# A change to a kernel

A Trainium2 kernel in raw Bass. Each change is traced through the code before it is run; then its result is given, and at the end why.

## The inputs

From the reference program:

~~~python
D_MODEL = 1024
BATCH = 1
SEQ = 512
DEPTH = 1
CTX_LEN = 256
GRID_W = 64
D_MIX = D_MODEL
RW_WIDTH = D_MIX // 2
RW_HEAD = 64
RW_HEADS = RW_WIDTH // RW_HEAD
DECAY_LORA = 64
AAA_LORA = 64
MLA_WIDTH = D_MIX - RW_WIDTH
MLA_HEADS = 8
QK_NOPE = 64
QK_ROPE = 32
QK_DIM = QK_NOPE + QK_ROPE
V_HEAD = MLA_WIDTH // MLA_HEADS
Q_LORA = 384
KV_LORA = 256
AXIS_DIM = QK_ROPE // 2
ROPE_THETA = 10000.0
Q_BLOCK = 128
NORM_EPS = 1e-6
LNX_EPS = 64e-5
ATTN_SCALE = QK_DIM ** -0.5
N_SHIFT = 3 * RW_WIDTH + 2 * DECAY_LORA + 2 * AAA_LORA
MLA_LAT = Q_LORA + KV_LORA + QK_ROPE
D_IN = N_SHIFT + RW_WIDTH + MLA_LAT + MLA_WIDTH
SPLITS = (N_SHIFT, N_SHIFT + RW_WIDTH, N_SHIFT + RW_WIDTH + MLA_LAT)
DEPTH_2 = 4
N_MIXERS = 3
HEAD_DIM = 64
MIX_WIDTH = D_MODEL
A_HEADS = 16
A_KV_HEADS = 4
A_GROUP = A_HEADS // A_KV_HEADS
A_IN = A_HEADS * HEAD_DIM + 2 * A_KV_HEADS * HEAD_DIM + MIX_WIDTH
B_HEADS = MIX_WIDTH // HEAD_DIM
WIN_H = 8
WIN_W = 16
C_HEADS = MIX_WIDTH // (2 * HEAD_DIM)
def setup_inputs(seed=0):
    out = dict(first_inputs(seed))
    for name, value in second_inputs(seed + 1).items():
        if name != "x":
            out[name + "_2"] = value
    return out
def setup_inputs(seed=0):
    import zlib
    import numpy as np
    out = dict(_drawn_inputs(seed))
    spreads = {}
    factors = {'ada_b': 3.98,
     'norm_g': 3.642,
     'rw_w2': 8.0,
     'rw_a0': 8.0,
     'rw_kk': 7.687,
     'rw_ka': 8.0,
     'rw_lnx_g': 8.0,
     'rw_lnx_b': 8.0,
     'mla_q_norm_g': 8.0,
     'mla_kv_norm_g': 8.0,
     'mla_w_uq': 4.961,
     'norm_g_2': 8.0,
     'ada_b_2': 7.901,
     'a_q_g_2': 8.0,
     'a_k_g_2': 8.0,
     'b_q_g_2': 8.0,
     'b_k_g_2': 8.0,
     'b_rpb_2': 8.0,
     'c_q_g_2': 8.0,
     'c_k_g_2': 8.0,
     'c_lam_q1_2': 64.0,
     'c_lam_k1_2': 64.0,
     'c_lam_q2_2': 7.788,
     'c_lam_k2_2': 22.007,
     'c_subln_g_2': 8.0}
    for name, (base, spread) in spreads.items():
        noise = np.random.default_rng([zlib.crc32(name.encode()), seed]).standard_normal(out[name].shape)
        drawn = base * np.exp(spread * noise) if base else spread * noise
        out[name] = jnp.asarray(drawn.astype(out[name].dtype))
    for name, factor in factors.items():
        out[name] = (out[name] * factor).astype(out[name].dtype)
    return out
~~~

## The kernel

This version passes the check below. Parts that the changes do not touch are left out, as marked.

~~~python
import math
from dataclasses import dataclass
from contextlib import ExitStack, contextmanager
import numpy as np
import concourse.bass as bass
from concourse import mybir
F32 = mybir.dt.float32
ALU = mybir.AluOpType
ACT = mybir.ActivationFunctionType
AX = mybir.AxisListType.X
P = 128
D = 1024
KT = D // P
SEQ, CTX = 512, 256
XT, CT = SEQ // P, CTX // P
NT = XT + CT
TOK = SEQ + CTX
GRID = 64
EPS = 1e-6
WCOLS = 512
# ... lines 21 to 23 left out
CH = 64
# ... lines 25 to 28 left out
Q_LORA, KV_LORA, QK_ROPE, QK_NOPE = 384, 256, 32, 64
# ... lines 30 to 93 left out
class Counter:
    def __init__(self, sem):
        self.sem, self.base, self.count = sem, 0, 0
    def tick(self, n=1):
        self.count += n
        return self.sem, n
    def now(self):
        return self.sem, self.count
    def at(self, n):
        return self.sem, self.base + n
class Weights:
# ... lines 105 to 109 left out
        self.through = []
# ... lines 111 to 134 left out
    def get(self, eng, again=None):
        n = self.next if again is None else again
        if again is None:
            self.next += 1
        _, rows, width = self.chunks[n]
        eng.wait_ge(self.loaded[n % self.SLOTS].sem, 16 * (n // self.SLOTS + 1))
        return self.slots[n % self.SLOTS][:, 0:rows * width].rearrange("p (k n) -> p k n", k=rows)
# ... lines 142 to 152 left out
    def counter(self, name):
        if name not in self.counters:
            self.counters[name] = Counter(self.stack.enter_context(self.nc.semaphore(name)))
        return self.counters[name]
# ... lines 157 to 231 left out
def mod_operations(pr, dve, w, sums, step, done, parts, block):
    silu = pr.silu_c[:, 16 * block:16 * block + 16].rearrange("p (v k) -> p v k", v=2)
    last = {}
    for k, v in sorted((k, v) for v, ks in parts for k in ks):
# ... lines 236 to 242 left out
        done += 1
        last[v] = done
# ... lines 245 to 251 left out
def mod_operands(pr, dve, silu_w, pick, block, step, chunks=1):
# ... lines 253 to 259 left out
    at = 2 * (chunks - 1 - c)
# ... lines 261 to 269 left out
        last = pe.matmul(ps[:, n * f:n * f + n], rows[:, P * f:P * f + P], pick[:, :], start=True, stop=True)
# ... lines 271 to 276 left out
def begin_stage(pr, out_t, bias_col, g_col):
    multiplied, copied, turned, operands = (pr.counter(s) for s in (
# ... lines 279 to 282 left out
    with pr.stage() as (block, local):
# ... lines 284 to 293 left out
        def _(pe):
# ... lines 295 to 303 left out
            def row_sums(c):
                w = pr.weights.get(pe)
# ... lines 306 to 311 left out
            def columns(c):
                pe.wait_ge(*copied.at(c + 1))
                mod_columns(pe, sums(c), rows[:, c % 2, :], pick).then_inc(*turned.tick())
# ... lines 315 to 328 left out
        def _(act):
            def square_of(i):
                if i == 0:
                    act.wait_ge(*pr.counter("x_loaded").now())
                if i == XT:
                    act.wait_ge(*pr.counter("fn_loaded").now())
# ... lines 335 to 342 left out
            def copy_rows(c):
                act.wait_ge(*multiplied.at(c + 1))
                if c >= 2:
                    act.wait_ge(*turned.at(c - 1))
# ... lines 347 to 355 left out
            for h in range(2):
# ... lines 357 to 360 left out
                for f in (4 * h + 2, 4 * h + 3):
                    for v, cols in enumerate((slice(0, SEQ), slice(SEQ, TOK))):
# ... lines 363 to 365 left out
        def _(pool):
            pool.memset(power[:, :], -0.5).then_inc(*chained.tick())
            for i in range(NT):
                c = slice(i, i + 1)
# ... lines 370 to 374 left out
        def _(dve):
# ... lines 376 to 389 left out
            for h in range(2):
                fs, gs = slice(4 * h, 4 * h + 4), slice(8 + 4 * h, 12 + 4 * h)
                dve.wait_ge(*turned.at(3 + h))
# ... lines 393 to 409 left out
                for f in (4 * h, 4 * h + 1):
                    for v, cols in enumerate((slice(0, SEQ), slice(SEQ, TOK))):
# ... lines 412 to 422 left out
def layer_in_stage(pr, layer, kind, ctx_out, q_t, k_t, v_s, z_s, follow=None):
# ... lines 424 to 427 left out
    rope = kind != "B"
# ... lines 429 to 432 left out
    for c, ck in enumerate(chunk_kinds):
        part = seen.get(ck, 0)
# ... lines 435 to 438 left out
    turns = [i for i, u in enumerate(units) if u[1] in ("q", "k", "kv")]
    turn_no = {u: i for i, u in enumerate(turns)}
    pairs = [(units[2 * g][0], units[2 * g][3] // 2) for g in range(n // 2)]
    plain = sum(c == 0 for c, _ in pairs)
    n_chunks = len(chunk_kinds)
    in_chunk = [sum(c == x for c, _ in pairs) for x in range(n_chunks)]
    HALF, KH = WCOLS // 2, KT // 2
    (g_loaded, tables, projected, squared, summed, rooted, normed, crossed, rotated, turned, moved,
# ... lines 447 to 451 left out
    (rope_loaded, products, p1_out, u2_out, u4_out, u3_out, left_summed, right_summed) = (pr.counter(s) for s in (
        "pj_rope_loaded", "st_products", "st_p1_out", "st_u2_out", "st_u4_out", "st_u3_out", "st_left", "st_right"))
    rope_at = 0 if n_chunks % 2 else WCOLS
    rope_t = z_s[:, 0:2, rope_at:rope_at + NT * 64].rearrange("p s (t f) -> p s t f", t=NT)
    flat = pr.X[:, :, :].rearrange("p t n -> p (t n)")
    w_next = pr.weights.next - 1
    with pr.stage() as (block, local):
        gains = local("gains", [P, 2, 64])
        tables_at = 2 * WCOLS + (4 * NT * 64 if rope else 2 * 64)
        work = local("early_work", [P, tables_at + 4 * HALF + (2 * WCOLS if rope else 0)])
        square = work[:, 0:2 * WCOLS].rearrange("p (u n) -> p u n", u=2)
        at = 2 * WCOLS + (2 * NT * 64 if rope else 2 * 64)
        cos_g = work[:, 2 * WCOLS:at].rearrange("p (g t f) -> p g t f", g=2, f=64)
        sin_g = work[:, at:at + 2 * NT * 64].rearrange("p (g t f) -> p g t f", g=2, f=64) if rope else None
# ... lines 466 to 471 left out
        cross = work[:, tables_at + 4 * HALF:].rearrange("p (u n) -> p u n", u=2) if rope else None
        tanh_z = cross if kind == "C" else local("tanh_z", [P, 2, WCOLS])
        block_sums = work[:, tables_at:tables_at + 4 * HALF]
        u2, terms = block_sums[:, 3 * HALF:4 * HALF], block_sums[:, 0:3 * HALF].rearrange("p (x n) -> p x n", x=3)
        p1, u4, u3 = (terms[:, x, :] for x in range(3))
        left = flat[:, 0:9 * KH * P].rearrange("p (u x k n) -> p u x k n", u=3, x=3, k=KH)
        def ps(i):
            return pr.bank(4 + (i + first_bank(kind, n)) % 4)
        def part_of(i, half):
            return ps(i)[:, HALF * half:HALF * half + HALF]
        def a_block(p, row, col):
            return pr.h_t[:, KH * col:KH * col + KH, P * (2 * p + row):P * (2 * p + row) + P]
        def right(c, x, ks):
            if c == n_chunks - 1:
                home = (flat[:, 9 * KH * P:9 * KH * P + KH * HALF],
                        xn[:, :, :].rearrange("p u n -> p (u n)"), rot[:, :, :].rearrange("p u n -> p (u n)"))[x]
                home = home[:, WCOLS * ks:WCOLS * ks + WCOLS]
            else:
                at = WCOLS if (n_chunks - 2 - c) % 2 == 0 else 0
                home = z_s[:, 2 * x + ks, at:at + WCOLS]
            return home.rearrange("p (k n) -> p k n", k=2)
# ... lines 493 to 499 left out
        def read_out(i):
            ck = units[i][1]
            if ck == "v":
                return v_copied.at(sum(u[1] in ("v", "kv") for u in units[:i + 1]))
            if ck == "z":
                return z_read.at(sum(u[1] == "z" for u in units[:i + 1]))
            return normed.at(turn_no[i] + 1)
        n_z = sum(u[1] == "z" for u in units)
        last_pair = len(pairs) - 1
        def wait_scores(pe):
            pe.wait_ge(*moved.at(len(turns)))
            pe.wait_ge(*v_copied.at(sum(u[1] in ("v", "kv") for u in units)))
        entry = Entry(scores=wait_scores,
# ... lines 513 to 520 left out
                      spare=flat[:, 9 * KH * P + KH * HALF:], residual_place=lambda sync: sync.wait_ge(*products.at(7 * (len(pairs) - plain))))
# ... lines 522 to 524 left out
        def _(pe):
            def turn(i):
# ... lines 527 to 534 left out
                last.then_inc(*turned.tick())
            def product(dst, lhs, rhs):
                for k in range(KH):
                    last = pe.matmul(dst, lhs[:, k, :], rhs[k // 2][:, k % 2, :], start=k == 0, stop=k == KH - 1)
                last.then_inc(*products.tick())
            def halves(block):
                return block[:, 0:2], block[:, 2:4]
            def sums_of(c, x):
                return right(c, x, 0), right(c, x, 1)
            def seven_products(g, w):
                c, p = pairs[g]
                x = g - plain
                lo, hi = 2 * g, 2 * g + 1
                b11, b21 = halves(w[:, 0:KH, 0:HALF]), halves(w[:, KH:KT, 0:HALF])
                t1, b22 = halves(w[:, 0:KH, HALF:WCOLS]), halves(w[:, KH:KT, HALF:WCOLS])
                s1, s2, s3, s4 = a_block(p, 1, 0), left[:, p, 0], left[:, p, 1], left[:, p, 2]
                product(part_of(lo, 0), a_block(p, 0, 0), b11)
                pe.wait_ge(*left_summed.at(4 * p + 4))
                pe.wait_ge(*right_summed.at(8 * c))
# ... lines 554 to 559 left out
                product(part_of(lo, 0), a_block(p, 0, 1), b21)
                product(part_of(lo, 1), s4, b22)
                product(part_of(hi, 1), s3, sums_of(c, 1))
            now, w = -1, None
            for g, (c, p) in enumerate(pairs):
                if c != now:
                    w, now = pr.weights.get(pe, None if c else w_next), c
# ... lines 567 to 571 left out
                if g >= plain:
# ... lines 573 to 582 left out
                if g + 1 == len(pairs) or pairs[g + 1][0] != c:
                    pr.weights.release(products.now() if g >= plain else projected.at(2 * plain - AHEAD))
# ... lines 585 to 594 left out
        def _(act):
            zs = 0
            def move(j):
                i = turns[j]
                c, ck, part, t = units[i]
                act.wait_ge(*turned.at(j + 1))
# ... lines 601 to 610 left out
            def take_first(x):
                act.wait_ge(*products.at(7 * x + 1))
                if x:
                    wait_projected(act, 2 * (plain + x) - 1)
                act.activation(p1, part_of(2 * (plain + x), 0), ACT.Copy).then_inc(*p1_out.tick())
            def read_unit(i):
# ... lines 617 to 628 left out
                elif ck == "v":
# ... lines 630 to 645 left out
            for g in range(len(pairs) + 2):
# ... lines 647 to 651 left out
                if plain <= g < len(pairs):
                    take_first(g - plain)
# ... lines 654 to 663 left out
        def _(pool):
            pool.memset(eps[:, :], EPS).then_inc(*pool_chained.tick())
            def scale_gains():
# ... lines 667 to 669 left out
                if rope:
                    pool.wait_ge(*rope_loaded.at(16))
            def table_of(g):
                if rope:
# ... lines 674 to 679 left out
                    last.then_inc(*tables.tick())
                else:
                    pool.tensor_copy(cos_g[:, g, 0, :], gains[:, g, :]).then_inc(*tables.tick())
# ... lines 683 to 688 left out
                    .then_inc(*averaged.tick())
            def cross_of(i):
                c, ck, part, t = units[i]
                j, h = turn_no[i], heads(units[i])
                g = 0 if ck == "q" else 1
                pool.wait_ge(*normed.at(j + 1))
                pool.wait_ge(*tables.at(table_order.index(g) + 1))
                xv = xn[:, j % 2, 0:64 * h].rearrange("p (h a s f) -> p h a s f", h=h, a=2, s=2)
                cv = cross[:, j % 2, 0:64 * h].rearrange("p (h a s f) -> p h a s f", h=h, a=2, s=2)
                sv = sin_g[:, g, t, :].rearrange("p (a s f) -> p a s f", a=2, s=2)
# ... lines 699 to 729 stand in the diff
                    mean_of(both[0])
                if g == 1:
                    scale_gains()
                    table_of(table_order[0])
                if rope:
                    for i in both:
# ... lines 736 to 750 stand in the diff
        def _(dve):
            steps = 0
            zs = 0
            kvs = 0
            def views(j):
                i = turns[j]
                h = heads(units[i])
                if units[i][1] == "kv":
                    dst = rot[:, j % 2, :].rearrange("p (h d f) -> p h d f", h=4, d=2)
                    first = dst[:, :, 0, :]
# ... lines 761 to 763 left out
                return (xn[:, j % 2, 0:64 * h].rearrange("p (h f) -> p h f", h=h),
                        cross[:, j % 2, 0:64 * h].rearrange("p (h f) -> p h f", h=h) if rope else None, first, dst)
            def inverse_of(j):
                nonlocal steps
                h = heads(units[turns[j]])
# ... lines 769 to 780 left out
            def normalize(j):
                i = turns[j]
# ... lines 783 to 785 left out
                if rope and j >= 2:
# ... lines 787 to 790 left out
            def gained(j):
                nonlocal steps
                i = turns[j]
# ... lines 794 to 797 left out
                if j >= 2:
                    dve.wait_ge(*turned.at(j - 1))
                dve.wait_ge(*tables.at(table_order.index(g) + 1))
                dst = dve.tensor_tensor(first, xv, wide(cos_g[:, g, t if rope else 0, :], 1, h), ALU.mult)
                if rope:
# ... lines 803 to 807 left out
            def rotate(j):
# ... lines 809 to 812 left out
                if units[turns[j]][1] == "kv":
# ... lines 814 to 819 left out
            for j, i in enumerate(turns):
# ... lines 821 to 835 left out
                    .then_inc(*z_gated.tick())
                zs += 1
            def left_sums(p):
                a11, a12, a21, a22 = a_block(p, 0, 0), a_block(p, 0, 1), a_block(p, 1, 0), a_block(p, 1, 1)
                if p == 0:
                    dve.wait_ge(*pr.counter("x_aside").now())
                wait_projected(dve, min(2 * p + 2, 2 * plain))
                dve.tensor_tensor(left[:, p, 1], a11, a21, ALU.subtract).then_inc(*left_summed.tick())
                dve.wait_ge(*left_summed.at(4 * p + 1))
                dve.tensor_tensor(a21, a21, a22, ALU.add).then_inc(*left_summed.tick())
                dve.wait_ge(*left_summed.at(4 * p + 2))
# ... lines 847 to 852 stand in the diff
                dve.wait_ge(*p1_out.at(x + 1))
                dve.tensor_tensor(u2[:, :], part_of(hi, 1), p1, ALU.add).then_inc(*u2_out.tick())
            def second_sum(x):
                lo = 2 * (plain + x)
                dve.wait_ge(*u2_out.at(x + 1))
                dve.wait_ge(*products.at(7 * x + 3))
                dve.tensor_tensor(u4, part_of(lo, 1), u2[:, :], ALU.add).then_inc(*u4_out.tick())
            def late_sums(x):
                lo, hi = 2 * (plain + x), 2 * (plain + x) + 1
                left_ps, right_ps = (ps(i).rearrange("p (u n) -> p u n", u=2) for i in (lo, hi))
                dve.wait_ge(*u4_out.at(x + 1))
                dve.wait_ge(*products.at(7 * x + 6))
                dve.tensor_tensor(left_ps, left_ps, terms[:, 0:2, :], ALU.add).then_inc(*projected.tick())
                dve.wait_ge(*products.at(7 * x + 7))
                dve.tensor_tensor(u3, part_of(hi, 1), u2[:, :], ALU.add).then_inc(*u3_out.tick())
                dve.wait_ge(*u3_out.at(x + 1))
                dve.tensor_tensor(right_ps, right_ps, terms[:, 2:0:-1, :], ALU.add).then_inc(*projected.tick())
            def gates_of(done):
# ... lines 871 to 876 stand in the diff
                js = [turn_no[i] for i in done if i in turn_no]
                for i in done:
                    if i in turn_no:
                        sum_of(i)
                if js:
                    inverse_of(js[0])
                    normalize(js[0])
                if seven:
                    early_sum(g - plain)
                if js:
                    normalize(js[1])
                    gained(js[0])
                if seven:
                    second_sum(g - plain)
                if js:
                    gained(js[1])
                if rope:
                    for j in js:
                        rotate(j)
                if parts and g == last_pair:
                    parts.vector(dve, "first")
                if not parts or g < len(pairs):
# ... lines 899 to 904 stand in the diff
                parts.vector(dve, "rest", lambda: gates_of((n - 2, n - 1)))
        @block.sync
        def _(sync):
            sync.dma_start(gains[:, 0, :], rows_to(gq[row], P)).then_inc(*g_loaded.tick(16))
            sync.dma_start(gains[:, 1, :], rows_to(gk[row], P)).then_inc(*g_loaded.tick(16))
            if rope:
                sync.dma_start(rope_t, pr.args["rope64"]).then_inc(*rope_loaded.tick(16))
            if parts:
                parts.sync(sync, "first")
                pr.weights.send(sync, taken[0] - 1)
# ... lines 915 to 918 left out
def bring_back(pr, sync):
    src = pr.x_aside.ap().rearrange("p (t n) -> p t n", t=NT)
    sync.dma_start(pr.X[:, :, :], src).then_inc(*pr.counter("x_back").tick(16))
def pair_units(pairs):
    units, groups = [], []
    for pair in pairs:
        if pair.get("joined"):
# ... lines 926 to 931 left out
def pair_attention(pr, local, pairs, next_mod, spare=None, entry=None):
    (scored, maxed, exped, filled, taken_a, taken_v, summed, scaled, mixed, finished, operands) = (
        pr.counter(s) for s in (
            "at_scored", "at_maxed", "at_exped", "at_turned", "at_moved_a", "at_moved_v", "at_chained", "at_weighted",
            "at_mixed", "at_stored", "mod_operands"))
    units, groups = pair_units(pairs)
    n = len(units)
    single = sum(not u["joined"] for u in units)
# ... lines 940 to 943 left out
        at = (c + 1) * single // 7
# ... lines 945 to 957 left out
    for i in range(n):
        for g in range(parts(i)):
            filled_at[i, g] = len(filled_at) + 1
            on_v = g == 1
            taken_at[i, g] = (taken_v if on_v else taken_a), sum(1 for _, h in taken_at if (h == 1) == on_v) + 1
# ... lines 963 to 1000 left out
    def gate_part(group, m):
        half = P * len(groups[group]["z"]) // 2
        return slice(half * m, half * m + half)
    def halves(x):
        return x.rearrange("p (x q) -> p x q", q=P)
    def tensor(pe, part):
# ... lines 1007 to 1098 left out
        def late_gate(i):
# ... lines 1100 to 1103 left out
            elif i == single + 1:
# ... lines 1105 to 1118 left out
        def sum_rows(i):
            w = pr.weights.get(pe)
# ... lines 1121 to 1145 left out
    def scalar(act, part):
# ... lines 1147 to 1171 left out
        def joined_exp(i, m):
            act.wait_ge(*maxed.at(2 * i + m + 1))
            act.wait_ge(*filled.at(filled_at[i - 3, parts(i - 3) - 1]))
            for t in range(2):
                cols, x = slice(CTX * t, CTX * t + CTX), 2 * m + t
# ... lines 1177 to 1214 left out
    def vector(dve, part, beside_second=None):
        def do_max(i, m):
# ... lines 1217 to 1225 left out
            if i in rows_at:
                c, half = rows_at[i], slice(256 * m, 256 * m + 256)
# ... lines 1228 to 1230 left out
        def do_inverse(i):
# ... lines 1232 to 1234 left out
            sums = slice(0, 4 if joined(i) else 2)
# ... lines 1236 to 1322 left out
def window_pairs(q_t, k_t, v_s, v_mixed, z_s):
    pairs = []
    for j in range(8):
        rows = [slice(64 * m, 64 * m + 64) for m in range(2)]
        head = [slice(64 * (2 * j + m), 64 * (2 * j + m + 1)) for m in range(2)]
# ... lines 1328 to 1331 left out
        pairs.append(dict(pair=j, tiles=tiles, dst=q_t[:, j, SEQ:TOK], shape=lambda x: x))
    for j in range(8):
        rows = [slice(64 * m, 64 * m + 64) for m in range(2)]
        head = [slice(64 * (2 * j + m), 64 * (2 * j + m + 1)) for m in range(2)]
        tiles = []
        for t in range(XT):
# ... lines 1338 to 1345 left out
            ks = [near[m] + [k_t[rows[m], j, SEQ:TOK]] for m in range(2)]
            v_near, x = {0: (v_s, 0), 1: (v_mixed, 0), 2: (v_mixed, 1), 3: (v_s, 2)}[t]
            vs = [[v_near[:, x, h], v_near[:, x + 1, h], v_s[:, XT, h], v_s[:, XT + 1, h]] for h in head]
            tiles.append(dict(window=WINDOW_KIND[t], keys=2 * CTX, q=qs, k=ks, v=vs, z=z_s[:, t, P * j:P * j + P]))
        dst = q_t[:, j, 0:SEQ].rearrange("p (r t c) -> p t r c", t=XT, c=QCOLS)
        pairs.append(dict(pair=j, tiles=tiles, dst=dst,
                          shape=lambda x: x.rearrange("p (t r c) -> p t r c", t=XT, c=QCOLS)))
    return pairs
def window_attention(pr, local, entry, q_t, k_t, v_s, z_s):
    (scored, biased, maxed, exped, filled, emptied, summed, scaled, mixed, finished, operands) = (
        pr.counter(s) for s in (
            "at_scored", "at_weighted", "at_maxed", "at_exped", "at_turned", "at_moved_a", "at_chained", "at_combined",
            "at_mixed", "at_stored", "mod_operands"))
# ... lines 1359 to 1363 left out
    pairs = window_pairs(q_t, k_t, v_s, v_mixed, z_s)
# ... lines 1365 to 1387 left out
    def biased_by(i):
        return 2 * sum(u["window"] is not None for u in units[:i + 1])
# ... lines 1390 to 1393 left out
        return emptied.at(max((x for x in spare_users if x < at), default=0))
# ... lines 1395 to 1410 left out
    def turned(i, g):
# ... lines 1412 to 1414 left out
    def tensor(pe, part):
        def do_score(i):
            if i >= 3:
                pe.wait_ge(*emptied.at(fills["probs", i - 3, parts(i - 3) - 1]))
            if i in rows_at:
                w = pr.weights.get(pe)
# ... lines 1421 to 1426 left out
            for a, size in enumerate(sizes):
                at = sum(sizes[:a])
# ... lines 1429 to 1433 left out
        def do_turn(i):
            pe.wait_ge(*exped.at(2 * i + 2))
            for g in range(parts(i)):
                for x in range(4):
                    kt, m = 2 * g + x // 2, x % 2
                    last = pe.transpose(turned(i, g)[:, P * x:P * x + P], prob_of(i, m)[:, P * kt:P * kt + P],
# ... lines 1440 to 1483 left out
    def scalar(act, part):
# ... lines 1485 to 1491 left out
        def take_turned(i, g):
# ... lines 1493 to 1495 left out
            act.activation(prob_t[:, i % 2, 4 * g:4 * g + 4, :], turned(i, g).rearrange("p (x q) -> p x q", q=P),
# ... lines 1497 to 1525 left out
    def vector(dve, part, beside_second=None):
        def do_max(i, m):
# ... lines 1528 to 1534 left out
            if i in rows_at:
                half = slice(256 * m, 256 * m + 256)
# ... lines 1537 to 1549 left out
        def mix_values(x, at):
            cols, late = slice(at, at + WCOLS), window[:, 3 * KCOLS:3 * KCOLS + 2]
# ... lines 1552 to 1633 left out
class Sevens:
    left_sums: object
    right_sums: object
    products: object
# ... lines 1638 to 1642 left out
def out_homes(local, tiles, z_s, k_t, v_s):
# ... lines 1644 to 1653 left out
    right = [[values[:, 0:size]] + [keys[:, size * x:size * x + size] for x in range(3)],
             [None] + [second[:, size * x:size * x + size] for x in range(3)]]
    right = [[x if x is None else x.rearrange("p (k n) -> p k n", k=KT // 2) for x in chunk] for chunk in right]
    return left, right, terms.rearrange("p (x n) -> p x n", x=4)
def out_sevens(pr, tiles, m_t, homes):
    (products, p1_out, u2_out, u4_out, u3_out, left_summed, right_summed) = (pr.counter(s) for s in (
        "st_products", "st_p1_out", "st_u2_out", "st_u4_out", "st_u3_out", "st_left", "st_right"))
    projected, gated = pr.counter("out_projected"), pr.counter("out_gated")
    left, right, terms = homes
    p1, u4, u3, u2 = (terms[:, x, :] for x in range(4))
    n, half_pairs = len(tiles), len(tiles) // 2
    KH, HALF = KT // 2, WCOLS // 2
# ... lines 1666 to 1670 left out
    def part(u, half):
        return pr.bank(4 + u % 4)[:, HALF * half:HALF * half + HALF]
    def both(u):
        return pr.bank(4 + u % 4).rearrange("p (u n) -> p u n", u=2)
    def block(p, row, col):
        t = tiles[2 * p + 1 - row]
        return m_t[:, KH * col:KH * col + KH, P * t:P * t + P]
    def left_sums(dve, p):
        a11, a12, a21, a22 = block(p, 0, 0), block(p, 0, 1), block(p, 1, 0), block(p, 1, 1)
        done = 4 * left_order.index(p)
        dve.tensor_tensor(left[:, p, 0], a21, a22, ALU.add).then_inc(*left_summed.tick())
        dve.tensor_tensor(left[:, p, 2], a11, a21, ALU.subtract).then_inc(*left_summed.tick())
        dve.wait_ge(*left_summed.at(done + 1))
        dve.tensor_tensor(left[:, p, 1], left[:, p, 0], a11, ALU.subtract).then_inc(*left_summed.tick())
        dve.wait_ge(*left_summed.at(done + 3))
        dve.tensor_tensor(left[:, p, 3], a12, left[:, p, 1], ALU.subtract).then_inc(*left_summed.tick())
    def right_sums(pool, c, w):
        b11, b12 = w[:, 0:KH, 0:HALF], w[:, 0:KH, HALF:WCOLS]
        b21, b22 = w[:, KH:KT, 0:HALF], w[:, KH:KT, HALF:WCOLS]
        t1, t2, t3, t4 = right[c]
        pool.tensor_tensor(t3, b22, b12, ALU.subtract).then_inc(*right_summed.tick())
        if t1 is None:
            t1 = b12
            pool.wait_ge(*right_summed.at(4 * c + 1))
        pool.tensor_tensor(t1, b12, b11, ALU.subtract).then_inc(*right_summed.tick())
        pool.wait_ge(*right_summed.at(4 * c + 2))
        pool.tensor_tensor(t2, b22, t1, ALU.subtract).then_inc(*right_summed.tick())
        pool.wait_ge(*right_summed.at(4 * c + 3))
        pool.tensor_tensor(t4, b21, t2, ALU.subtract).then_inc(*right_summed.tick())
    def seven_products(pe, c, p, w, beside=lambda at: None):
        x = number(c, p)
        hi, lo = unit(x), unit(x) + 1
        t1, t2, t3, t4 = right[c]
        b11, b21, b22 = w[:, 0:KH, 0:HALF], w[:, KH:KT, 0:HALF], w[:, KH:KT, HALF:WCOLS]
        t1 = w[:, 0:KH, HALF:WCOLS] if t1 is None else t1
        def product(dst, lhs, rhs):
            for k in range(KH):
                last = pe.matmul(dst, lhs[:, k, :], rhs[:, k, :], start=k == 0, stop=k == KH - 1)
            last.then_inc(*products.tick())
        if lo >= 4:
            pe.wait_ge(*gated.at(lo - 3))
        product(part(lo, 0), block(p, 0, 0), b11)
        pe.wait_ge(*left_summed.at(4 * left_order.index(p) + 4))
        pe.wait_ge(*right_summed.at(4 * c + 4))
        product(part(hi, 1), left[:, p, 1], t2)
# ... lines 1716 to 1718 left out
        product(part(hi, 0), block(p, 1, 1), t4)
        pe.wait_ge(*u4_out.at(x + 1))
        product(part(lo, 0), block(p, 0, 1), b21)
        beside(0)
        product(part(hi, 1), left[:, p, 2], t3)
        beside(1)
        product(part(lo, 1), left[:, p, 3], b22)
    def take_first(act, x):
        act.wait_ge(*products.at(7 * x + 1))
# ... lines 1728 to 1730 left out
    def early_sum(dve, x):
        dve.wait_ge(*products.at(7 * x + 2))
        dve.wait_ge(*p1_out.at(x + 1))
        dve.tensor_tensor(u2, part(unit(x), 1), p1, ALU.add).then_inc(*u2_out.tick())
    def second_sum(dve, x):
        dve.wait_ge(*products.at(7 * x + 3))
        dve.wait_ge(*u2_out.at(x + 1))
        dve.tensor_tensor(u4, part(unit(x) + 1, 1), u2, ALU.add).then_inc(*u4_out.tick())
    def right_late(dve, x):
        hi = unit(x)
        dve.wait_ge(*products.at(7 * x + 6))
# ... lines 1742 to 1745 left out
    def left_late(dve, x):
        lo = unit(x) + 1
        dve.wait_ge(*products.at(7 * x + 7))
        dve.tensor_tensor(both(lo), both(lo), terms[:, 0:2, :], ALU.add).then_inc(*projected.tick())
    return Sevens(left_sums, right_sums, seven_products, take_first, early_sum, second_sum, right_late, left_late)
def layer_out_stage(pr, m_t, z_s, k_t, v_s):
    projected, gated, added, spread, gates_copied, stored = (pr.counter(s) for s in (
        "out_projected", "out_gated", "out_added", "gate_spread", "gates_copied", "stored"))
    w_next = pr.weights.next
    pairs = [(c, p) for c in range(2) for p in range(XT // 2)]
    with pr.stage() as (block, local):
# ... lines 1757 to 1760 left out
        def _(pe):
# ... lines 1762 to 1765 left out
            for x, (c, p) in enumerate(pairs):
                if p == 0:
                    w = pr.weights.get(pe)
                if x:
                    sevens.products(pe, c, p, w)
# ... lines 1771 to 1776 left out
                if 2 * p + 2 == XT:
                    pr.weights.release(pr.counter("st_products").now())
# ... lines 1779 to 1785 left out
        def _(pool):
            for c in range(2):
                sevens.right_sums(pool, c, pr.weights.get(pool, w_next + c))
        @block.vector
        def _(dve):
            def gate_of(u):
                c, t = divmod(u, XT)
                cols = slice(WCOLS * c, WCOLS * c + WCOLS)
# ... lines 1794 to 1798 left out
                if u == 0:
                    dve.wait_ge(*pr.counter("x_back").now())
# ... lines 1801 to 1815 left out
        def _(sync):
            pr.weights.send(sync)
            for u in range(2 * XT):
                c, t = divmod(u, XT)
                cols = slice(WCOLS * c, WCOLS * c + WCOLS)
# ... lines 1821 to 1826 left out
def out_norm_stage(pr, tiles, m_t, bias_col, g_col, next_bank, columns=False, ctx_2=False):
# ... lines 1828 to 1832 left out
    x_aside, x_back = pr.counter("x_aside"), pr.counter("x_back")
# ... lines 1834 to 1840 left out
    with pr.stage() as (block, local):
# ... lines 1842 to 1856 left out
        def _(pe):
# ... lines 1858 to 1874 left out
            for c in range(2):
                w = pr.weights.get(pe)
# ... lines 1877 to 1888 left out
                pr.weights.release(projected.now())
            w = pr.weights.get(pe)
# ... lines 1891 to 1940 left out
        def _(dve):
# ... lines 1942 to 1968 left out
            for c in range(2):
                for i, t in enumerate(tiles):
                    v = 0 if t < XT else 1
                    cols = slice(WCOLS * c, WCOLS * c + WCOLS)
# ... lines 1973 to 1993 left out
        def _(pool):
# ... lines 1995 to 1999 left out
            def root_of(j):
                c = slice(j, j + 1)
# ... lines 2002 to 2008 left out
            for c in range(2):
                for i, t in enumerate(tiles):
                    cols = slice(WCOLS * c, WCOLS * c + WCOLS)
                    pool.wait_ge(*gated.at(u + 1))
                    if u == 0 and not ctx_2:
                        pool.wait_ge(*x_back.now())
# ... lines 2015 to 2025 left out
        def _(sync):
# ... lines 2027 to 2030 left out
            def put_aside(t):
                dst = pr.x_aside.ap().rearrange("p (t n) -> p t n", t=NT)[:, t, :]
                sync.dma_start(dst, pr.X[:, t, :]).then_inc(*x_aside.tick(16))
# ... lines 2034 to 2043 left out
def out_seven_stage(pr, tiles, m_t, z_s, k_t, v_s, bias_col, g_col, next_bank, columns=False):
# ... lines 2045 to 2049 left out
    x_aside, x_back = pr.counter("x_aside"), pr.counter("x_back")
    products = pr.counter("st_products")
    n = len(tiles)
    half_pairs = n // 2
    pairs = [(c, p) for c in range(2) for p in range(half_pairs)]
    w_next = pr.weights.next
    with pr.stage() as (block, local):
# ... lines 2057 to 2207 left out
        def _(pool):
# ... lines 2209 to 2213 left out
            def add(u):
# ... lines 2215 to 2217 left out
                if u == 0:
                    pool.wait_ge(*x_back.now())
# ... lines 2220 to 2237 left out
        def _(sync):
            def put_aside(t):
                dst = pr.x_aside.ap().rearrange("p (t n) -> p t n", t=NT)[:, t, :]
                sync.dma_start(dst, pr.X[:, t, :]).then_inc(*x_aside.tick(16))
# ... lines 2242 to 2282 left out
        at = 2 * NC * CH + NC * HEAD + XC * HEAD
# ... lines 2284 to 2307 left out
def shift_stage(pr, us, gate_s, masks, lora_w, ones, lnx, b):
# ... lines 2309 to 2312 left out
    products, p1_out, u2_out, u4_out, u3_out, weight_sums, token_sums = (pr.counter(s) for s in (
# ... lines 2314 to 2318 left out
    KH, HALF, CHALF = KT // 2, SEQ // 2, CTX // 2
# ... lines 2320 to 2335 left out
        at = P * ((2 * q + row) % 4)
        return w[:, KH * col:KH * col + KH, at:at + P]
    def t_block(row, h):
        ks = slice(KH * row, KH * row + KH)
# ... lines 2340 to 2360 left out
    with pr.stage() as (block, local):
        @block.tensor
        def _(pe):
            def product(q, r, h, lhs, rhs):
# ... lines 2365 to 2368 left out
                last.then_inc(*products.tick())
# ... lines 2370 to 2403 left out
        def _(act):
# ... lines 2405 to 2415 left out
            for q in range(1, tiles // 2):
                act.wait_ge(*products.at(7 * q - 6))
# ... lines 2418 to 2430 left out
        def _(pool):
            def sums_of(q):
# ... lines 2433 to 2435 left out
                if x >= 2:
                    pool.wait_ge(*products.at(7 * x - 7))
                pool.tensor_tensor(s[:, 1], a11, a21, ALU.subtract).then_inc(*weight_sums.tick())
# ... lines 2439 to 2441 left out
                pool.tensor_tensor(s[:, 0], a21, a11, ALU.subtract).then_inc(*weight_sums.tick())
                pool.wait_ge(*weight_sums.at(4 * x + 3))
                pool.tensor_tensor(s[:, 2], a12, s[:, 0], ALU.subtract).then_inc(*weight_sums.tick())
# ... lines 2445 to 2462 left out
        def _(dve):
# ... lines 2464 to 2470 left out
            for i, (first, b1, b2) in enumerate(((0, b12, b11), (0, c12, c11), (2, b22, b12), (2, c22, c12),
# ... lines 2472 to 2476 left out
                dve.tensor_tensor(sums[:, first], b1, b2, ALU.subtract).then_inc(*token_sums.tick())
# ... lines 2478 to 2513 left out
            def early_sum(q):
                dve.wait_ge(*products.at(7 * q - 5))
# ... lines 2516 to 2519 left out
            def second_sum(q):
                dve.wait_ge(*u2_out.at(q))
                dve.wait_ge(*products.at(7 * q - 4))
# ... lines 2523 to 2525 left out
            def late_sums(q):
                dve.wait_ge(*u4_out.at(q))
                dve.wait_ge(*products.at(7 * q - 1))
# ... lines 2529 to 2531 left out
                dve.wait_ge(*products.at(7 * q))
# ... lines 2533 to 2539 left out
            for q in range(1, tiles // 2):
# ... lines 2541 to 2553 left out
                if q == 5:
                    dve.wait_ge(*lam_exps.at(1))
                    dve.tensor_tensor(lam[:, 4:5], lam[:, 2:3], lam[:, 3:4], ALU.subtract).then_inc(*lam_chained.tick())
# ... lines 2557 to 2602 left out
        at = 5 * big + small * i
        b[name] = work[:, at:at + small].rearrange("p (d c t) -> p d c t", d=2, c=XC)
    at = 0
# ... lines 2606 to 2615 left out
def rwkv_prepare_stage(pr, p, us, lora, ones, b, lnx, gate_s, mix_t, latent):
# ... lines 2617 to 2624 left out
    v_turned, projected, lat_squared, lat_rooted, normed, turned, moved, z_read, lat_chained = (pr.counter(n) for n in (
# ... lines 2626 to 2662 left out
    with pr.stage() as (block, local):
# ... lines 2664 to 2668 left out
        def _(act):
# ... lines 2670 to 2690 left out
            def take(x):
# ... lines 2692 to 2710 left out
                if x >= 2:
                    act.wait_ge(*turned.at(x - 1))
                act.wait_ge(*lat_rooted.at(x + 1))
                act.activation(rows[:, x % 2, 0:w], ps[:, 0:w], ACT.Copy, scale=root[:, x % 2, :]).then_inc(*normed.tick())
            def move(x):
# ... lines 2716 to 2718 left out
                act.wait_ge(*turned.at(x + 1))
# ... lines 2720 to 2758 left out
        def _(pe):
# ... lines 2760 to 2793 left out
            def turn(x):
# ... lines 2795 to 2801 left out
                last.then_inc(*turned.tick())
# ... lines 2803 to 2871 left out
        def _(dve):
# ... lines 2873 to 2912 left out
            for d in range(2):
# ... lines 2914 to 2924 left out
                dve.tensor_tensor(ex[:, :], run[:, :], dec[:, :], ALU.subtract).then_inc(*summed.tick())
# ... lines 2926 to 2977 left out
def rwkv_core_stage(pr, p, masks, b):
# ... lines 2979 to 3000 left out
    def done(i):
# ... lines 3002 to 3015 left out
    with pr.stage() as (block, local):
# ... lines 3017 to 3030 left out
        W, S, Y, U = 0, 2, 4, 6
        X, B = 6, 4
        @block.tensor
        def _(pe):
            for i, job in enumerate(jobs):
                name, d, chunks, left, right, _, _ = job
                if i >= 8:
                    pe.wait_ge(*done(i - 8))
# ... lines 3039 to 3046 left out
            def products(bank, lhs, rhs, i, half=None):
# ... lines 3048 to 3051 left out
                for c in range(a, e):
                    for h in range(2):
                        s = slice(64 * h, 64 * h + 64)
                        out = pr.bank(bank)[s, width * (c - a):width * (c - a) + width]
                        right = rhs[s, d, c, :]
                        if half is not None:
                            out = out.rearrange("p (b m) -> p b m", m=m)
                            right = right.rearrange("p (b two m) -> p b two m", two=2, m=m)[:, :, int(half), :]
                        last = pe.matmul(out, lhs[s, d, c, :], right, start=True, stop=True)
                return last
            def finish(i):
# ... lines 3063 to 3067 left out
                else:
                    pe.wait_ge(*done(12 + i))
                products(B + i % 2, x_s, b["inv_t"], i, half=1 - d).then_inc(*p_done.tick())
            for i, (li, m, bi) in enumerate(steps):
# ... lines 3072 to 3079 left out
                else:
                    pe.wait_ge(*done(14 + i))
                products(X + i % 2, n_m[li % 2], b["inv"], i).then_inc(*x_done.tick())
# ... lines 3083 to 3163 left out
        def _(dve):
            for i in v_jobs:
# ... lines 3166 to 3170 left out
                if name == "nt":
# ... lines 3172 to 3178 left out
                    dve.wait_ge(*begun.now())
                    dve.tensor_tensor(t, t, wide(single(eye, 1 - d), 1, len(chunks)), ALU.add).then_inc(*begun.tick())
                    dve.wait_ge(*begun.now())
# ... lines 3182 to 3184 left out
            for i, (li, m, bi) in enumerate(steps):
# ... lines 3186 to 3188 left out
                products = step_ps(B + i % 2, e - a, CH // 2).rearrange("p c (b m) -> p c b m", m=m)
                dve.wait_ge(*p_done.at(i + 1))
                dve.tensor_tensor(t, t, products, ALU.add).then_inc(*added.tick())
# ... lines 3192 to 3282 left out
        pairs = []
# ... lines 3284 to 3290 left out
        pair_attention_stage(pr, pairs, next_mod=True, spare=kept)
def mla_heads_stage(pr, latent, q_t, k_t, v_s, mix_t, b, lnx, gate_s):
    (projected, taken_a, built, turned, moved_a, moved_v, chained) = (pr.counter(n) for n in (
        "pj_projected", "pj_taken_a", "pj_built", "pj_turned", "pj_moved_a",
        "pj_moved_v", "pj_chained"))
# ... lines 3296 to 3304 left out
    with pr.stage() as (block, local):
# ... lines 3306 to 3308 left out
        rope = local("rope32", [P, 2, NT, QK_ROPE])
# ... lines 3310 to 3315 left out
        def _(pool):
# ... lines 3317 to 3327 left out
            pool.tensor_tensor(kr, kr, rope[:, 0, :, :], ALU.mult).then_inc(*pool_chained.tick())
# ... lines 3329 to 3331 left out
        def _(pe):
            def turn(i):
# ... lines 3334 to 3341 left out
                last.then_inc(*turned.tick())
# ... lines 3343 to 3372 left out
        def _(act):
            def move(i):
                kind, t = units[i]
                act.wait_ge(*turned.at(i + 1))
# ... lines 3377 to 3380 left out
            for i, (kind, t) in enumerate(units):
                act.wait_ge(*projected.at(i + 1))
                if i >= 2:
                    act.wait_ge(*turned.at(i - 1))
                for j, ps in enumerate(views(i)):
                    hs = slice(4 * j, 4 * j + 4)
# ... lines 3387 to 3402 left out
        def _(dve):
            def move(i):
                kind, t = units[i]
                dve.wait_ge(*turned.at(i + 1))
# ... lines 3407 to 3430 left out
            for i, (kind, t) in enumerate(units):
# ... lines 3432 to 3434 left out
                if i >= 2:
                    dve.wait_ge(*turned.at(i - 1))
# ... lines 3437 to 3463 left out
        def _(sync):
            sync.dma_start(rope[:, :, :, :], pr.args["rope32"]).then_inc(*rope_loaded.tick(16))
# ... lines 3466 to 3469 left out
    pairs = []
# ... lines 3471 to 3531 left out
def diff_attention(pr, local, entry, layer, units, o_s, z_s, m_t):
    (scored, maxed, exped, filled, emptied, inverted, ratioed, combined, mixed, stored, operands) = (
        pr.counter(s) for s in (
            "at_scored", "at_maxed", "at_exped", "at_turned", "at_moved_a", "at_chained", "at_weighted", "at_combined",
            "at_mixed", "at_stored", "mod_operands"))
    squared, summed, rooted, gained, normed, pool_chained, gain_loaded = (pr.counter(s) for s in (
        "sub_squared", "sub_summed", "sub_rooted", "sub_gated", "sub_chained", "sub_pool_chained", "sub_loaded"))
    gated, gated_v, turned, moved = (pr.counter(s) for s in ("out_gated", "out_moved_v", "out_turned", "out_moved_a"))
# ... lines 3540 to 3593 left out
    def tensor(pe, part):
# ... lines 3595 to 3653 left out
        for j, t in enumerate(order):
# ... lines 3655 to 3661 left out
            last.then_inc(*turned.tick())
    def scalar(act, part):
# ... lines 3664 to 3718 left out
        for j, t in enumerate(order):
            act.wait_ge(*turned.at(j + 1))
# ... lines 3721 to 3788 left out
    def gpsimd(pool):
# ... lines 3790 to 3803 left out
        def square_of(i):
# ... lines 3805 to 3808 left out
            done = o_s[:, order[x // 2], WCOLS * (x % 2):WCOLS * (x % 2) + WCOLS]
# ... lines 3810 to 3861 left out
def build(nc, args, out):
    pr = Program(nc, args, out)
    a = args
    pr.X = pr.keep("x_tiles", [P, NT, D])
    pr.h_t = pr.keep("h_t", [P, KT, TOK])
    pr.par = pr.keep("params", [P, NPARAM])
    pr.eye = pr.keep("eye", [P, P])
    pr.silu_c = pr.keep("silu_c", [P, 32])
    pr.mu_self = pr.keep("mu_self", [P, SHIFT_TILES])
    pr.half_w0a0 = pr.keep("half_w0a0", [P, 16])
    pr.one_ka = pr.keep("one_ka", [P, 4])
    pr.ones = pr.keep("ones_column", [P, 2])
    pr.mod_sums = pr.keep("mod_sums", [P, 24, 2])
    pr.modulation = pr.keep("modulation", [P, 24, 2])
    pr.norm_scale = pr.keep("norm_scale", [P, 8, 2])
    pr.lam = pr.keep("lam", [P, 8])
    pr.rpb_pad = nc.dram_tensor("rpb_pad", [16 * 15 * P], F32)
    pr.x_aside = nc.dram_tensor("x_aside", [P, NT * D], F32)
    pr.rpb_wide = nc.dram_tensor("rpb_wide", [16 * 15 * QCOLS * SPAN], F32)
    pr.weights = Weights(pr)
# ... lines 3882 to 3926 left out
~~~

## The check

Each version is built for the chip and then run in the instruction-level simulator with its race detector on. The run must end, and the outputs must be finite and agree with the reference within bounds. A version can fail by a data race, a semaphore race, a deadlock, NaN or inf, wrong values, a read of memory that it has not written, or a refusal by the build. The simulator fills memory that was never written with NaN and refuses most reads of bytes that still belong to an earlier tile. The race detector takes semaphore waits and drains, with what follows from them, as order. Queue order serves between TensorE's matmuls and transposes, except in the row-tile case below; on another engine it does not order a compute instruction's write after an earlier compute instruction's read, whatever the distance. It also counts as data races, when nothing orders them, two engines on one PSUM bank and 32-partition quadrant, reads included; two matmuls from different row tiles of one tiling mode into one bank and quadrant; and two Pool instructions in which different Q7 cores both read or both write the same 16 partitions, the cores being counted from each operand's start partition. A wait on an engine's compute instruction covers its earlier compute instructions. Most reads of SBUF or PSUM bytes last written under another tensor's name are refused, padding included.

## Change 1, to the kernel above

~~~diff
--- before.py
+++ after.py
@@ -699,31 +699,6 @@
                 if j >= 2:
                     pool.wait_ge(*rotated.at(j - 1))
                 pool.tensor_tensor(cv, xv[:, :, :, ::-1, :], wide(sv, 1, h), ALU.mult).then_inc(*crossed.tick())
-            def right_sums(c, piece):
-                w = pr.weights.get(pool, w_next + c)
-                ks = slice(2 * (piece // 4), 2 * (piece // 4) + 2)
-                hs = slice(KH + 2 * (piece // 4), KH + 2 * (piece // 4) + 2)
-                b11, b12 = w[:, ks, 0:HALF], w[:, ks, HALF:WCOLS]
-                b21, b22 = w[:, hs, 0:HALF], w[:, hs, HALF:WCOLS]
-                t2, t3, t4 = (right(c, x, piece // 4) for x in range(3))
-                if c >= 3 and piece == 0:
-                    pool.wait_ge(*products.at(7 * (sum(in_chunk[:c - 1]) - plain)))
-                if c == n_chunks - 1 and piece == 0:
-                    pool.wait_ge(*pr.counter("x_aside").now())
-                    pool.wait_ge(*turned.at(len(turns)))
-                done = 8 * (c - 1) + piece
-                if piece % 4:
-                    pool.wait_ge(*right_summed.at(done))
-                if piece % 4 == 0:
-                    last = pool.tensor_tensor(t3, b22, b12, ALU.subtract)
-                elif piece % 4 == 1:
-                    last = pool.tensor_tensor(b12, b12, b11, ALU.subtract)
-                elif piece % 4 == 2:
-                    last = pool.tensor_tensor(t2, b22, b12, ALU.subtract)
-                else:
-                    last = pool.tensor_tensor(t4, b21, t2, ALU.subtract)
-                last.then_inc(*right_summed.tick())
-            piece = 0
             for g in range(len(pairs) + 1):
                 both = [i for i in (2 * g - 2, 2 * g - 1) if i in turn_no]
                 if both:
@@ -736,15 +711,6 @@
                         cross_of(i)
                 if g == plain:
                     table_of(table_order[1])
-                if g < len(pairs):
-                    c = pairs[g][0]
-                    left_here = sum(x == c for x, _ in pairs[g:])
-                    if g and c + 1 < n_chunks:
-                        for _ in range(-(-(8 - piece) // left_here)):
-                            right_sums(c + 1, piece)
-                            piece += 1
-                    if left_here == 1:
-                        piece = 0
             if parts:
                 parts.gpsimd(pool)
         @block.vector
@@ -847,6 +813,30 @@
                 dve.tensor_tensor(left[:, p, 0], a21, a11, ALU.subtract).then_inc(*left_summed.tick())
                 dve.wait_ge(*left_summed.at(4 * p + 3))
                 dve.tensor_tensor(left[:, p, 2], a12, left[:, p, 0], ALU.subtract).then_inc(*left_summed.tick())
+            def right_sums(c, piece):
+                w = pr.weights.get(dve, w_next + c)
+                ks = slice(2 * (piece // 4), 2 * (piece // 4) + 2)
+                hs = slice(KH + 2 * (piece // 4), KH + 2 * (piece // 4) + 2)
+                b11, b12 = w[:, ks, 0:HALF], w[:, ks, HALF:WCOLS]
+                b21, b22 = w[:, hs, 0:HALF], w[:, hs, HALF:WCOLS]
+                t2, t3, t4 = (right(c, x, piece // 4) for x in range(3))
+                if c >= 3 and piece == 0:
+                    dve.wait_ge(*products.at(7 * (sum(in_chunk[:c - 1]) - plain)))
+                if c == n_chunks - 1 and piece == 0:
+                    dve.wait_ge(*pr.counter("x_aside").now())
+                    dve.wait_ge(*turned.at(len(turns)))
+                done = 8 * (c - 1) + piece
+                if piece % 4:
+                    dve.wait_ge(*right_summed.at(done))
+                if piece % 4 == 0:
+                    last = dve.tensor_tensor(t3, b22, b12, ALU.subtract)
+                elif piece % 4 == 1:
+                    last = dve.tensor_tensor(b12, b12, b11, ALU.subtract)
+                elif piece % 4 == 2:
+                    last = dve.tensor_tensor(t2, b22, b12, ALU.subtract)
+                else:
+                    last = dve.tensor_tensor(t4, b21, t2, ALU.subtract)
+                last.then_inc(*right_summed.tick())
             def early_sum(x):
                 hi = 2 * (plain + x) + 1
                 dve.wait_ge(*products.at(7 * x + 2))
@@ -871,6 +861,7 @@
                 for i in done:
                     if units[i][1] == "z":
                         gate_of(i)
+            piece = 0
             for g in range(len(pairs) + 1):
                 done = [i for i in (2 * g - 2, 2 * g - 1) if i >= 0]
                 seven = plain <= g < len(pairs)
@@ -899,6 +890,15 @@
                     gates_of(done)
                 if 1 <= g <= 3:
                     left_sums(g - 1)
+                if g < len(pairs):
+                    c = pairs[g][0]
+                    left_here = sum(x == c for x, _ in pairs[g:])
+                    if g and c + 1 < n_chunks:
+                        for _ in range(-(-(8 - piece) // left_here)):
+                            right_sums(c + 1, piece)
+                            piece += 1
+                    if left_here == 1:
+                        piece = 0
                 if plain <= g < len(pairs):
                     late_sums(g - plain)
             if parts:
~~~

### Trace

1. Hunks in order.
 - Hunk 1 removes `right_sums` and `piece = 0` from the Pool block. With them go Pool's waits on the weight-loaded semaphore, `products`, `x_aside`, `turned` and `right_summed`.
 - Hunk 2 removes the calls at the end of Pool's `g` loop.
 - Hunk 3 adds the same function in the vector block. It reads weight slots and writes b12 in place, and writes the homes of `right(c, x, ks)` in `z_s`, `flat`, `xn` and `rot`.
 - Hunk 4 adds `piece = 0` in the vector block.
 - Hunk 5 adds the calls after `left_sums(g - 1)` and before `late_sums(g - plain)`.
 - No space, tag or shape changes.

2. Is each operand legal on the new engine? All operands are SBUF fp32 slices starting at partition 0, so both inputs of each `tensor_tensor` start in one quadrant. The Trainium skill's VectorE page warns about two SBUF inputs starting in different quadrants, which does not arise here.

3. Is the chain within four pieces ordered? Take c=1.
 - Piece 0 writes t3 from b22 and b12.
 - Piece 1 waits `right_summed.at(1)`, then overwrites b12.
 - Piece 2 waits 2 and reads b12.
 - Piece 3 waits 3 and reads t2.
 `if piece % 4: dve.wait_ge(*right_summed.at(done))` supplies the same-engine waits; for the read-after-write pairs, at pieces 2 and 3, they are the waits that the VectorE page says are needed despite the DRAIN. Piece 4 works on other rows (`ks` 2:4), so skipping its wait is harmless.

4. Do the piece counts stay right? With three pairs per chunk:
 - At g=0 nothing is issued.
 - At g=1, `left_here`=2 gives 4 pieces, and g=2 gives 4 more, so c=1 gets 8.
 - For c=2: g=3 gives ceil(8/3)=3 pieces (0, 1, 2), g=4 gives ceil(5/2)=3 (3, 4, 5), and g=5 gives 2 (6, 7).
 PE's `right_summed.at(8 * c)` is 8 for c=1 and 16 for c=2. Both totals are met.

5. Can DVE hang on `products` for c>=3, piece 0? With c=3, the call at g=6 waits for 7*(6-3)=21 products, which are pairs 3 to 5. The last of them needs `second_sum` and the left and right sums, all issued on DVE by g=5. `late_sums` at g=5 has already waited for `products.at(7 * x + 7)` with x=2, that is 21. This closes.

6. Can DVE hang on `turned.at(len(turns))` for the last chunk? That wait comes after the iteration's `rotate` calls, so the data for the last turns may already be produced. Whether PE issues those turns before a later `seven_products`, which needs `u4_out` from a later DVE iteration, lies in lines 573 to 594. These are left out, so the question stays open and is not counted as a finding.

7. What else lives in the homes now written from DVE? For a chunk that is not the last, the home is `z_s[:, 2 * x + ks, at:at + WCOLS]`, with `at = WCOLS if (n_chunks - 2 - c) % 2 == 0 else 0`. The rope source is `z_s[:, 0:2, rope_at:rope_at + NT * 64]`, with `rope_at = 0 if n_chunks % 2 else WCOLS`.
 - n_chunks=5: `rope_at` is 0. For c=1, 5-2-1=2 is even, so `at`=512 and the homes are disjoint. For c=2, 1 is odd, so `at`=0, and t2's home rows 0 and 1, columns 0 to 511, lie over `rope_t`, columns 0 to 383.
 - n_chunks=8: `rope_at` is 512. For c=1 `at`=0, which is disjoint. For c=2 `at`=512, which overlaps again.
 So in a rope layer with more than three chunks, c=2 reuses the rope bytes.

8. Who reads `rope_t`, and when? Pool builds the tables: `table_of(table_order[0])` at g=1, and `if g == plain: table_of(table_order[1])` at g=3. The body is in lines 674 to 679, partly left out. Its rope branch makes the cos and sin tables for a gain, after `scale_gains` has waited on `rope_loaded`. `rope_t` is the only printed destination of that DMA, so it is the source of both tables.

9. Was the old order sound? On Pool, `table_of(table_order[1])` stood before `right_sums(2, 0)` in iteration 3. Piece 1 waited on piece 0's increment, and a wait on a compute instruction covers the earlier compute instructions of its engine. Piece 2, chunk 2's first write into `z_s[:, 0]`, was therefore ordered after the table reads. That protection came from the waits removed in hunk 1.

10. Does DVE have an equivalent order now? At DVE g=3, piece 2 writes `right(2, 0, 0)`, which is `z_s[:, 0, at:at + 512]`. Among the waits that DVE passes before it are these:
 - `gained` waits `tables.at(table_order.index(g) + 1)`, but the done units are 4 and 5 of chunk 0. They are of one kind, so if they are turns this is the first table, count 1.
 - `rotate` needs the crosses of units 4 and 5. Pool issues `cross_of` in its iteration 3 before `if g == plain:`, so those increments precede the second table.
 - `early_sum` and `second_sum` depend on PE's products and ACT's `p1_out`. PE's right operands for c=1 now come from DVE itself, so this path no longer carries Pool's progress.
 - Pieces 0 and 1 wait for loaded weights and for `right_summed`, now counted by DVE.
 None reaches Pool's second `table_of`. Tables count 2 is awaited only when a unit of the other gain is handled, after chunk 0.

11. Do later pieces have the same fault? Piece 6 writes `z_s[:, 1]` at g=5. By then, if units 6 and 7 are turns, their `rotate` at g=4 has waited on crosses that Pool issues after `table_of(table_order[1])`, which orders it. Only piece 2, over the first half of the rope source, is bare. The engines are independent and the Trainium skill states that they synchronise only through semaphores, so Pool's read and DVE's write are unordered.

12. The other homes: the last chunk's `xn` and `rot` are covered by the wait on all turns, since a turn follows the rotation, which follows Pool's cross. `flat` is covered by `x_aside`. Both close.

13. Weighing: the race on `rope_t` in `z_s`, between Pool's second table and DVE's piece 2 for c=2, is met at g=3 of the first rope layer and has no wait on any schedule. Overwritten cos values could also give wrong numbers, but the detector needs only the missing order. The possible hang on `turned` comes later and rests on unseen lines. The forecast is a data race.

Verdict before the run: it fails with a data race (chance of passing: 9 in 100).

### Result

The version failed with a data race.

~~~text
RaceCondition: Single-core race (core 0)
WRITE(z_l0) without proper synchronization with prior op READ(z_l0) which is Pool instruction #329, but this WRITE is only synchronized with Pool instructions through #328.
Prior Instruction I-14684 :  PL TensorTensor out=[dt.float32@early_work_14_set+1024:[[4608, 128], [1, 384]]] in=[dt.float32@z_l0_set:[[6144, 128], [1, 384]], dt.float32@gains_14_set:[[128, 128], [0, 6], [1, 64]]] op=AluOpType.mult 
Current Instruction I-15013 : DVE TensorTensor wait:S[st_right]>=18 out=[dt.float32@z_l0_set:[[6144, 128], [1, 512]]] in=[dt.float32@weights1_set+2304:[[4096, 128], [512, 2], [1, 256]], dt.float32@weights1_set+256:[[4096, 128], [512, 2], [1, 256]]] op=AluOpType.subtract  update:S[st_right]++1
~~~

## Trying a fix

Step 10 found it: DVE I-15013, piece 2 of chunk 2, overwrites `z_l0_set` columns 0 to 511 after Pool order only through #328, while #329 (I-14684) reads columns 0 to 383 for the cosine table. DVE needs the second `tables` count before that write.

~~~diff
--- before.py
+++ after.py
@@ -829,4 +829,6 @@
                 if piece % 4:
                     dve.wait_ge(*right_summed.at(done))
+                if rope and c == 2 and piece == 2:
+                    dve.wait_ge(*tables.at(2))
                 if piece % 4 == 0:
                     last = dve.tensor_tensor(t3, b22, b12, ALU.subtract)
~~~

The second `tables` increment follows both tables' reads, so pieces 2 and 6 are covered. Pool needs only the normalizations and earlier rotations in its iteration 3, which DVE has issued by then, so the new wait should end. The larger risk is the open point of step 6: DVE waits for `turned.at(len(turns))` before later sums are issued, and a left-out PE order may turn that into a deadlock. Chance of passing: 60 in 100.

The patched version passed the check.

The run confirms that DVE's second-`tables` wait before piece 2 removes the race and that the wait on `turned` does not deadlock in the simulator; the patched version was not run on a chip. The patch cures the fault and keeps all of change 1. It gives up the overlap of that write with Pool's second table. The forecast's "Pool needs only" is false: `cross_of` also waits for `tables`, and the bodies of `mean_of` and `table_of` are partly left out.

## Why change 1 failed

The deciding rule, that engines synchronise only through semaphores, is on the Trainium skill's overview page. Before the change the pieces of chunk 2 ran on Pool after both `table_of` calls, with `pool.wait_ge(*right_summed.at(done))` between. On DVE the same semaphore counts DVE's own increments and says nothing of Pool. By that rule a chip could also compute a wrong cosine table (not run).

The trace in hindsight. Step 10 decided it, on the reuse found in step 7. The message confirms piece 2 of chunk 2. The inputs at 2304 and 256 are b22 and b12 for `ks` 0:2. The rope read at offset 0 means an odd chunk count, the case that step 7 worked as n_chunks=5, so the output at offset 0 needs an even `c`. `st_right` >= 18 then leaves `c` = 2, with done = 8*(2-1)+2 = 10 and a counter base of 8, since `c` = 4 would need done = 26. Step 8's source bytes, inferred past left-out lines, are settled for the racing table by the printed read of `z_l0`. Step 10's "one kind" for chunk 0 rested on left-out unit lists. Step 6's possible hang stayed open in the trace. The patched version keeps that wait and passed, so no hang occurs in the simulator.

To carry over. When work that reuses a buffer moves to another engine, check each earlier read and write of that buffer on the old engine: list which instruction of the old engine the new engine's waits actually reach, since waits on the moved work's own semaphore no longer cover the old engine.
